# A change to a kernel

A Trainium2 kernel in raw Bass. Each change is traced through the code before it is run; then its result is given, and at the end why.

## The inputs

From the reference program:

~~~python
D_MODEL = 2048
BATCH = 1
SEQ = 256
DEPTH = 2
CTX_LEN = 256
GRID_W = 64
Q_BLOCK = 128
ROPE_THETA = 10000.0
EPS = 1e-6
GQA_HEADS = 8
GQA_KV_HEADS = 2
GQA_GROUP = GQA_HEADS // GQA_KV_HEADS
GQA_HEAD_DIM = 128
GQA_WIDTH = GQA_HEADS * GQA_HEAD_DIM
MLA_HEADS = 8
MLA_NOPE_DIM = 128
MLA_ROPE_DIM = 64
MLA_QK_DIM = MLA_NOPE_DIM + MLA_ROPE_DIM
MLA_V_DIM = 128
MLA_Q_RANK = 512
MLA_KV_RANK = 512
MLA_WIDTH = MLA_HEADS * MLA_V_DIM
D_MIX = GQA_WIDTH + MLA_WIDTH
IN_SIZES = (GQA_WIDTH, GQA_KV_HEADS * GQA_HEAD_DIM, GQA_KV_HEADS * GQA_HEAD_DIM, GQA_WIDTH,
            MLA_Q_RANK, MLA_KV_RANK, MLA_ROPE_DIM, MLA_WIDTH)
D_IN = GQA_WIDTH + 2 * GQA_KV_HEADS * GQA_HEAD_DIM + GQA_WIDTH + MLA_Q_RANK + MLA_KV_RANK + MLA_ROPE_DIM + MLA_WIDTH
DEPTH_2 = 1
CHUNK = 64
Q_BLOCK_2 = 2 * CHUNK
MIX_WIDTH = D_MODEL
ATTN_WIDTH = MIX_WIDTH // 2
ATTN_HEADS = 8
ATTN_HEAD_DIM = ATTN_WIDTH // ATTN_HEADS
LRU_WIDTH = MIX_WIDTH - ATTN_WIDTH
LRU_BLOCKS = 8
CONV_WIDTH = 4
def setup_inputs(seed=0):
    out = dict(first_inputs(seed))
    for name, value in second_inputs(seed + 1).items():
        if name != "x":
            out[name + "_2"] = value
    return out
def setup_inputs(seed=0):
    import zlib
    import numpy as np
    out = dict(_drawn_inputs(seed))
    spreads = {}
    factors = {'b_ada': 5.084,
     'norm_g': 8.0,
     'q_gain': 8.0,
     'k_gain': 8.0,
     'cq_gain': 8.0,
     'ckv_gain': 8.0,
     'conv_b_2': 3.819,
     'lru_b_a_2': 38.438,
     'lru_b_x_2': 8.0,
     'g_attn_out_2': 2.913,
     'g_lru_out_2': 3.094}
    for name, (base, spread) in spreads.items():
        noise = np.random.default_rng([zlib.crc32(name.encode()), seed]).standard_normal(out[name].shape)
        drawn = base * np.exp(spread * noise) if base else spread * noise
        out[name] = __import__('jax').numpy.asarray(drawn.astype(out[name].dtype))
    for name, factor in factors.items():
        out[name] = (out[name] * factor).astype(out[name].dtype)
    return out
~~~

## The kernel

This version passes the check below. Parts that the changes do not touch are left out, as marked.

~~~python
from contextlib import ExitStack
import numpy as np
import concourse.bass as bass
from concourse import mybir
F32 = mybir.dt.float32
F32R = mybir.dt.float32r
U32 = mybir.dt.uint32
ALU = mybir.AluOpType
ACT = mybir.ActivationFunctionType
AX_X = mybir.AxisListType.X
P = 128
D = 2048
DC = D // P
S = 256
# ... lines 15 to 17 left out
HEADS = 8
KV_HEADS = 2
HD = 128
ROPE_D = 64
RANK = 512
RC = RANK // P
SLOTS = 2
HALVES = 4
TILES = 16
PANEL = TILES * P
GRID_W = 64
# ... lines 29 to 31 left out
EARLY = 4
EARLY_STEPS = 2 * TOPK
EARLY_SLOTS = 3
DENSE_SLOTS = 4
# ... lines 36 to 42 left out
CTX, LAT = 0, 1
GQA_SCALE = float(HD) ** -0.5
MLA_SCALE = float(HD + ROPE_D) ** -0.5
COLS = {}
# ... lines 47 to 51 left out
    COLS[_name] = _n
    _n += _w
NCOLS = _n
CONSTS = {}
_n = 0
for _name, _w in (("cos", S), ("sin", S), ("cos2", S), ("sin2", S), ("swap", P), ("swap2", P),
                  ("ident", P), ("mask", P), ("iota", TOPK), ("token", 2 * HEADS)):
    CONSTS[_name] = _n
    _n += _w
NCONSTS = _n
# ... lines 62 to 70 stand in the diff
    panels = [(0, "ada", i) for i in range(DC)]
    for layer in range(DEPTH):
        first = (("k", 2), ("v", 2), ("kr", 1), ("q", 8)) if layer else (("q", 8), ("k", 2), ("v", 2), ("kr", 1))
        for kind, n in first + (("cq", 4), ("ckv", 4), ("g", 16), ("uqr", 1), ("uqn", 2), ("ukn", 2), ("uv", 2), ("out", DC)):
# ... lines 75 to 79 left out
    for kind, n in (("out", DC), ("pq", DC), ("pk", 1), ("u", N_EXP // P)):
        panels += [(2, kind, i) for i in range(n)]
    return panels
def build(nc, panels, ada, xin, cvec, cols_d, consts_d, bada_d, bf_d, peer_u, peer_v, out):
    plan = make_plan()
    ctx = ExitStack()
    with ctx:
        def sb(name, shape, dt=F32):
            return ctx.enter_context(nc.sbuf_tensor(name, shape, dt))
        def sem(name):
            return ctx.enter_context(nc.semaphore(name))
        psum = ctx.enter_context(nc.psum_tensor("psum", [P, 8, 512], F32))
        HL = 0
        HALF = DC * T2
        AR = HL + 2 * HALF
        RING = AR + 10752
        WHL = RING + SLOTS * PANEL
        ADAR = WHL + HALVES * PANEL
# ... lines 98 to 102 left out
        xstore = nc.dram_tensor("xstore", [P, DC * S], F32).ap()
        dots = nc.dram_tensor("dots", [N_EXP * S, 1], F32).ap()
        gstore = nc.dram_tensor("gstore", [P, DC * T2], F32).ap()
        def region(off, *shape):
            n = int(np.prod(shape))
            v = memh[:, off:off + n] if off < AR else memr[:, off - AR:off - AR + n]
            if len(shape) == 2:
                v = v.rearrange("p (a b) -> p a b", a=shape[0])
            if len(shape) == 3:
                v = v.rearrange("p (a b c) -> p a b c", a=shape[0], b=shape[1])
            return v
        def split_view(name, off, *shape):
            return nc.alloc_sbuf_tensor_at(name, [P] + list(shape), F32R, offset=(base_h if off < AR else base_r) + 4 * off)
        first_u = len(plan) - N_EXP // P
# ... lines 117 to 124 stand in the diff
        for j in range(37):
            slot_of[first_1 + j] = ((first_1 % SLOTS, (first_1 + 1) % SLOTS, SPARE)[j % 3])
        for j in range(37, first_2 - first_1):
            slot_of[first_1 + j] = (first_1 + j) % SLOTS
        use_of, holder_of, holder = [], [], {}
        for i, s_ in enumerate(slot_of):
# ... lines 131 to 140 left out
        h_hi, h_lo = split_view("h_hi", HL, DC, T2), split_view("h_lo", HL + HALF, DC, T2)
# ... lines 142 to 144 left out
        cols = sb("cols", [P, NCOLS])
        consts = sb("consts", [P, NCONSTS])
        bada = sb("bada", [P, N_ADA])
        bf = sb("bf", [P, 1])
        ones = sb("ones", [P, P])
        eps_t = sb("eps_t", [P, 1])
        mod = sb("mod", [P, N_ADA, 2])
        scl = sb("scl", [P, DC, 2])
        junk = sb("junk", [P, D], mybir.dt.bfloat16)
        sq = sb("sq", [P, 3, T2])
        root1 = junk[:, 0:2 * S].bitcast(F32)
        rt = region(WHL + (HALVES - 1) * PANEL // 2, 2, T2)
# ... lines 157 to 161 left out
        sc = sb("sc", [P, DC, 2])
        stat = sb("stat", [P, 3, 4])
        def col(name, i=0):
            return cols[:, COLS[name] + i:COLS[name] + i + 1]
# ... lines 166 to 171 stand in the diff
        x_in = [sem(f"x_in{i}") for i in range(2)]
        x_out = sem("x_out")
        adak_used = sem("adak_used")
        sc_ready = sem("sc_ready")
        adak_ready = sem("adak_ready")
        adak_row = sem("adak_row")
        adak_col = sem("adak_col")
# ... lines 179 to 184 left out
        xh_ready = sem("xh_ready")
        xl_ready = sem("xl_ready")
        modulated = sem("modulated")
# ... lines 188 to 190 left out
        scale_in = [sem(f"scale_in{i}") for i in range(SCALE_SLOTS)]
        shift_in = [sem(f"shift_in{i}") for i in range(SHIFT_SLOTS)]
        ada_used = sem("ada_used")
        out_full = sem("out_full")
        evac = {"V": sem("evac_dve"), "A": sem("evac_act")}
        sq_ready = sem("sq_ready")
        sq_used = sem("sq_used")
        rinv_ready = sem("rinv_ready")
        normed = sem("normed")
        mean_ready = sem("mean_ready")
        y_ready = sem("y_ready")
        y_split = sem("y_split")
        xn_ready = sem("xn_ready")
# ... lines 204 to 240 left out
        setup_done = sem("setup_done")
        stages = []
        totals = dict(out=0, V=0, A=0, N=0, sq=0, ms=0, swap=0, unit=0, head=0, xn=0, ada=0, xh=0, xl=0, md=0, half=0, gate=0)
        split_out = []
        split_of = {}
        outs = []
        ada_after = {}
        gate_slot, gate_use = [], []
        def stage(kind, **kw):
            st = dict(kind=kind, n0=dict(totals), k=len(stages), **kw)
            stages.append(st)
            return st
# ... lines 253 to 281 left out
        def norm(groups):
            st = stage("norm", groups=groups, engines=("pe", "act", "dve"), seam=bool(groups[0].get("summed")))
            for gr in groups:
                gr.update(sq0=totals["sq"], ms=totals["ms"], xn=totals["xn"])
                gr.update(md=totals["md"], xh=totals["xh"])
                if gr.get("summed"):
                    gr["summed"]["sums"] = gr
                totals["sq"] += len(gr["x"]) * (2 if "fused" in gr else 1)
                totals["ms"] += 2 if "fused" in gr else 1
                gr["xl"] = totals["xl"]
                if "hi" in gr:
                    totals["xl"] += len(gr["x"])
                    totals["xn"] += DC // 2 if gr.get("early") else len(gr["x"])
                    totals["xh"] += len(gr["x"])
                    totals["md"] += sum(not dve_modulates(gr, c) for c in range(DC)) if "streams" in gr else 0
            return st
# ... lines 298 to 344 left out
        X = region(AR, DC, T2)
        for layer in range(DEPTH):
            lo = 0 if layer == 0 else S
# ... lines 348 to 355 left out
            H = region(HL + HALF, DC, T2)
            G1 = region(HL + HALF // 2, 8, T2)
            G2 = region(AR + 6656, 8, T2)
            Y1 = region(HL + HALF, 8, T2)
            Y2 = q
            kn = region(HL + HALF // 2, 8, T2)
# ... lines 362 to 375 stand in the diff
                           "g": (None, lo)}[kind]
                o = dict(x=(h_hi[:, :, t0:T2], h_lo[:, :, t0:T2]), w=T2 - t0, eng="V" if t0 == 0 else "A", act=ACT.Copy)
                if kind == "g":
                    o.update(store=gstore[:, i * T2 + t0:i * T2 + T2], eng="A", act=ACT.Silu)
                else:
                    o["dst"] = (dst if kind == "kr" else dst[:, i, :])[:, t0:T2]
                turns = [dict(turn=[vT[:, b, P * t:P * t + P] for t in range(4)], after=[outs[-2], outs[-1]],
                              eng="VA"[b], dst=v[:, b, :, :], view="p (t d) -> p t d", act=ACT.Copy)
# ... lines 384 to 394 left out
            groups, made = of_q + of_k + of_kr, q_made + k_made + [range(kr0, kr0 + 1)]
            if layer:
                groups, made = of_k + of_kr + of_q, k_made + [range(kr0, kr0 + 1)] + q_made
# ... lines 398 to 462 left out
        X = X[:, :, S:T2]
        H = region(HL + DC * S, DC, S)
# ... lines 465 to 485 left out
        norm([dict(x=[X[:, c, :] for c in range(DC)], w=D, y=[H[:, c, :] for c in range(DC)], summed=summed, fused=True,
                   gain=[("final_g", c) for c in range(DC)], streams=[(slice(0, S), LAT)], a=ADA0[2], **halves)])
# ... lines 488 to 498 left out
        mix = gemm(g, 42, in2)
# ... lines 500 to 509 left out
        mixed = stage("mixed", engines=("pe", "act", "dve"))
        mix["groups"] = mixed["groups"] = []
        for first, gain in ((0, "g_attn"), (8, "g_lru")):
# ... lines 513 to 524 left out
        summed = gemm(g, DC, out2)
# ... lines 526 to 528 left out
        norm([dict(x=[X2[:, c, :] for c in range(DC)], w=D, y=[H2[:, c, :] for c in range(DC)],
                   streams=[(slice(0, S), LAT)], a=ADA0[2] + 3 * DC, summed=summed, **halves)])
# ... lines 531 to 536 left out
        add(queries, [dict(turn=[H2[:, 4 * b + j, 0:P] for j in range(4)], eng="VA"[b % 2], act=ACT.Copy,
                           dst=hx[:, 512 * b:512 * b + 512]) for b in range(4)])
# ... lines 539 to 557 left out
        st = gemm(g, N_EXP // P, dense)
# ... lines 559 to 564 left out
        final = stage("final", engines=("pe", "act", "dve"), sq0=totals["sq"])
        stage("store_out", x=X2, engines=("sp",))
        assert totals["ada"] == N_ADA - DC, totals
        for st in stages:
# ... lines 569 to 571 left out
            if st["kind"] == "norm" and "hi" in st["groups"][0]:
                nxt = next(s_ for s_ in stages[st["k"]:] if s_["kind"] == "gemm")
                st["next"], nxt["norm"] = nxt, st
                if st["groups"][0].get("summed"):
# ... lines 576 to 588 stand in the diff
            if me in ("act", "dve") and st.get("seam"):
                upto = 0
            if me != "sp" and "follows" in st or me == "pe" and "after_split" in st:
                upto = 0
            for e in ("pe", "act", "dve"):
                if e != me and ended(e, upto):
                    eng.wait_ge(done[e], ended(e, upto))
            n_in = [sum(s["kind"] == "load_x" and s["part"] == i for s in stages[:st["k"]]) for i in range(2)]
# ... lines 597 to 603 stand in the diff
            if n_out and me in ("act", "dve") and st["kind"] == "gemm":
                eng.wait_ge(x_out, 16 * n_out)
        def bank(n):
            return psum[:, n, :]
# ... lines 608 to 623 left out
        def sums_bank2(group):
            return bank(4 if group else 7)[:, 0:S]
        ROPE_SWAPS = (5, 7, 9, 11)
        ROPE_TURNS = (7, 9, 11, 13)
# ... lines 628 to 637 stand in the diff
                s_ = (i - first_u) % DENSE_SLOTS
                sp.dma_start(region(dense_at[s_], PANEL), panels[i]).then_inc(u_in[s_], 16)
            def load_panel(i):
                if slot_of[i] == SPARE:
                    sp.dma_start(spare, panels[i].rearrange("p (a b) -> p a b", b=S)).then_inc(w_in_s[SPARE], 16)
                    return
                sp.dma_start(raw_at(i, PANEL), panels[i]).then_inc(w_in_s[slot_of[i]], 16)
            def load_next(i):
                holder = holder_of[i]
                if holder is None:
                    if i >= first_2:
                        sp.wait_ge(ada_used, N_ADA - DC)
                    elif slot_of[i] == SPARE:
                        gr = stages_norm1["groups"][0]
                        sp.wait_ge(x_out, 16 * nout)
                        sp.wait_ge(xn_ready, gr["xn"] + len(gr["x"]))
# ... lines 654 to 658 left out
            for st in stages:
                if st["kind"] == "load_x" and st["k"] > 0:
# ... lines 661 to 666 left out
                    src = (xin if st["src"] == "xin" else xstore).rearrange("p (c t) -> p c t", c=DC)
                    c0 = 8 * st["part"]
                    src = src[:, c0:c0 + st["x"].shape[1], :]
                    dst = st["x"] if st["x"].shape[2] == src.shape[2] else st["x"][:, :, S:T2]
                    sp.dma_start(dst, src).then_inc(x_in[st["part"]], 16)
# ... lines 672 to 678 left out
                elif st["kind"] == "load_c2":
                    begin(sp, "sp", st)
                    sp.dma_start(cact[:, 0, :], cvec[2:3, :].broadcast_to([P, D])).then_inc(c2_in, 16)
                elif st["kind"] == "store_x":
                    begin(sp, "sp", st)
                    sp.dma_start(xstore.rearrange("p (c t) -> p c t", c=DC), st["x"][:, :, S:T2]).then_inc(x_out, 16)
                    nout += 1
                elif st["kind"] == "store_out":
                    for c in range(0, DC, 4):
# ... lines 688 to 705 stand in the diff
                    upto = min(max(gs) + 1 + ahead, first_u + SLOTS) if gs else nxt
                    if st.get("early"):
                        while nxt < len(plan):
                            if nxt == first_u + SLOTS:
# ... lines 710 to 715 left out
                            if nxt - DENSE_SLOTS >= first_u:
                                sp.wait_ge(lo_ready, split_of[nxt - DENSE_SLOTS]["half"] + 2)
# ... lines 718 to 764 left out
        vexp = small(TOPK)
        assert small_at[0] <= AR + 6144
        early_in = [sem(f"early_in{i}") for i in range(EARLY_SLOTS)]
        early_used = sem("early_used")
# ... lines 769 to 778 stand in the diff
                for i in range(per):
                    n = gr["sq0"] + per * p_ + i
                    pool.wait_ge(sq_ready, n + 1)
                    if p_ == 0:
                        pool.sem_inc(sq_used, 1)
                        continue
                    total = sq[:, 2, w * i:w * i + w]
                    if p_ > 1:
                        pool.wait_ge(sq_used, n - per + 1)
                    pool.tensor_tensor(total, total, sq[:, n % 2, 0:w], ALU.add).then_inc(sq_used, 1)
# ... lines 789 to 794 left out
            for n in range(DC, N_ADA - DC):
# ... lines 796 to 799 left out
                pool.wait_ge(ada_used, n - 1)
                pool.dma_start(adar[:, n % 2, :], ada[n]).then_inc(ada_in[n % 2], 16)
# ... lines 802 to 969 left out
        def pe_output(pe, o, chunks=None, split=None):
# ... lines 971 to 1006 left out
        def pe_stats(pe, gr, first=0, end=None):
            w = gr["x"][0].shape[-1]
            if gr["ms"] >= 2 and first == 0:
                pe.wait_ge(rinv_ready, gr["ms"] - 1)
            for j in range(first, len(gr["x"]) if end is None else end):
                n = gr["sq0"] + j
                pe.wait_ge(sq_ready, n + 1)
                pe.matmul(bank(4 + gr["ms"] % 2)[:, 0:w], ones[:, :], sq[:, n % 2, 0:w], start=j == 0,
                          stop=j == len(gr["x"]) - 1).then_inc(sq_used, 1)
# ... lines 1016 to 1079 left out
                        pe_squares2(pe, 0, c)
                if p_ >= LY0 + 6:
                    for c in range(3):
                        pe_squares2(pe, 1, 3 * (p_ - LY0 - 6) + c)
# ... lines 1084 to 1105 stand in the diff
                if not gr.get("early") and not gr.get("summed"):
                    pe_stats(pe, gr)
            for gr in gs:
                stats(gr)
        def pe_attend(pe, st):
            us = st["units"]
            def emptied(b):
                o = [o for o in st["follows"]["outs"] if o["bank"] == b][-1]
                pe.wait_ge(evac[o["eng"]], o["ev"] + 1)
            def score(u):
# ... lines 1116 to 1119 left out
                if "follows" in st and u is us[0]:
                    pe.wait_ge(roped, max(gr["sw"] for gr in st["follows"]["inside"] if "rope" in gr) + 1)
                    pe.wait_ge(normed, max(gr["ms"] for gr in st["follows"]["inside"]) + 1)
                    for e in ("V", "A"):
                        pe.wait_ge(evac[e], max(o["ev"] for o in st["follows"]["outs"] if o["eng"] == e and "gate" not in o) + 1)
# ... lines 1125 to 1168 left out
        def pe_final(pe, st):
            def squares(c):
                n = st["sq0"] + c
                pe.wait_ge(sq_ready, n + 1)
                pe.matmul(bank(4)[:, 0:S], ones[:, :], squares2[n % 4], start=c == 0, stop=c == DC - 1).then_inc(sq_used, 1)
# ... lines 1174 to 1186 left out
                    squares(2 * c2 - 4)
                    squares(2 * c2 - 3)
            for c in range(DC - 4, DC):
# ... lines 1190 to 1201 stand in the diff
        def raw_panel(g):
            if g < first_u:
                return spare if slot_of[g] == SPARE else raw_at(g, TILES, P), w_in_s[slot_of[g]], 16 * (use_of[g] + 1)
            n, s_ = divmod(g - first_u, DENSE_SLOTS)
# ... lines 1206 to 1221 left out
        def half_views(slot, m, i):
            hi, lo_ = w_hi[:, m % HALVES, :, :], w_lo[:, m % HALVES, :, :]
            if slot is spare:
                hi, lo_ = (w.rearrange("p (a b) w -> p a (b w)", b=2) for w in (hi, lo_))
# ... lines 1226 to 1239 left out
        def dve_half(dve, o, i):
            m = o["half"] + i
            dve.wait_ge(hi_ready, m + 1)
            a, hi, lo_ = half_views(raw_panel(o["g"])[0], m, i)
            dve.tensor_tensor(lo_, a, hi.bitcast(F32), ALU.subtract).then_inc(lo_ready, 1)
# ... lines 1245 to 1332 left out
        def act_squares(act, gr):
            for j, x in enumerate(gr["x"]):
                n = gr["sq0"] + j
                if n >= 2:
                    act.wait_ge(sq_used, n - 1)
                act.activation(sq[:, n % 2, 0:x.shape[-1]], x, ACT.Square).then_inc(sq_ready, 1)
        def act_roots(act, gr, chain):
            w = gr["x"][0].shape[-1]
            r1, r2 = root1[:, 0:w], gr["rt"][:, w:2 * w]
            act.wait_ge(normed, gr["ms"])
            act.wait_ge(sq_used, gr["sq0"] + 2 * len(gr["x"]))
            chain(act.activation(r1, bank(4 + gr["ms"] % 2)[:, 0:w], ACT.Ln, bias=eps_t[:, :], scale=1.0 / gr["w"]))
            act.activation(gr["rt"][:, 0:w], r1, ACT.Exp, scale=-1.0).then_inc(rinv_ready, 1)
# ... lines 1346 to 1348 left out
            act.activation(r2, r2, ACT.Exp, scale=-0.5).then_inc(rinv_ready, 1)
        def act_root(act, gr, chain):
            if "fused" in gr:
                act_roots(act, gr, chain)
                return
            act.wait_ge(sq_used, gr["sq0"] + len(gr["x"]))
            if gr["ms"] >= 2:
                act.wait_ge(normed, gr["ms"] - 1)
            w = gr["x"][0].shape[-1]
# ... lines 1358 to 1373 stand in the diff
                if not gr.get("early") and not gr.get("summed"):
                    act_squares(act, gr)
            def root(gr):
                if not gr.get("early"):
# ... lines 1378 to 1383 left out
            for gr in gs:
# ... lines 1385 to 1387 left out
                def rounded(c):
                    if "streams" in gr and not dve_modulates(gr, c):
                        act.wait_ge(modulated, gr["md"] + sum(not dve_modulates(gr, i) for i in range(c + 1)))
                    act.activation(gr["hi"][c], ys[c], ACT.Copy).then_inc(xh_ready, 1)
                if "streams" in gr and not gr.get("early"):
                    turned = None
                    for c, y in enumerate(ys):
                        act.wait_ge(xn_ready, gr["xn"] + c + 1)
                        if not dve_modulates(gr, c):
                            for s_, v_ in gr["streams"]:
                                ins = act.activation(y[:, s_], y[:, s_], ACT.Identity, bias=mod[:, gr["a"] + c, v_:v_ + 1],
                                                     scale=scl[:, c, v_:v_ + 1])
# ... lines 1400 to 1608 left out
        def act_peer(act, st, chain):
            def weigh(p):
# ... lines 1611 to 1615 left out
                for i, j in enumerate(PE_ROWS):
# ... lines 1617 to 1621 left out
                    act.activation(diags[:, q % DIAGS, :], ident, ACT.Identity,
                                   scale=late_coefs[:, m, j:j + 1]).then_inc(diag_ready, 1)
# ... lines 1624 to 1631 left out
        def act_final(act, st, chain):
            for b in range(4):
                act.activation(yacc[:, 1, 512 * b:512 * b + 512], bank(b), ACT.Copy).then_inc(fin_copied, 1)
            act.preload_act_table_set("natural_log_exp_and_others")
            for c in range(DC):
                n = st["sq0"] + c
                act.wait_ge(fin_taken, c + 1)
                if c >= 4:
                    act.wait_ge(sq_used, n - 3)
                act.activation(squares2[n % 4], X2[:, c, :], ACT.Square).then_inc(sq_ready, 1)
            act.wait_ge(sq_used, st["sq0"] + DC)
            chain(act.activation(fin_rinv, bank(4)[:, 0:S], ACT.Ln, bias=eps_t[:, :], scale=1.0 / D))
            act.activation(fin_rinv, fin_rinv, ACT.Exp, scale=-0.5).then_inc(fin_root, 1)
        @block.scalar
        def _(act):
            link = [0]
            def chain(ins):
                link[0] += 1
                ins.then_inc(act_link, 1)
# ... lines 1651 to 1666 stand in the diff
            a = n if n < DC else n + DC
            if n < DC:
                dve.wait_ge(shift_in[n % SHIFT_SLOTS], 16 * (n // SHIFT_SLOTS + 1))
                w = region(shift_at[n % SHIFT_SLOTS], D)
            else:
                dve.wait_ge(ada_in[n % 2], 16 * ((n - DC) // 2 + 1))
                w = adar[:, n % 2, :]
            both = a < ADA0[1] + 2 * DC
            for v_, m in ((0, CTX), (1, LAT)) if both else ((1 if a < ADA0[2] else 0, LAT),):
                chain(dve.tensor_tensor_reduce(junk[:, :], w, cact[:, v_, :], 1.0, 0.0, ALU.mult, ALU.add,
# ... lines 1677 to 1696 stand in the diff
                dve.scalar_tensor_tensor(scl[:, :, v_], mod[:, a:a + DC, v_], 1.0, cols[:, gc:gc + DC], ALU.add, ALU.mult)
        def dve_gemm(dve, st, chain):
            def part(o, i):
                dve_half(dve, o, i)
            def regained(i):
                x, c = st["regain"][i]
                if i in (0, DC // 2):
                    n_in = sum(s_["kind"] == "load_x" and s_["part"] == c // 8 for s_ in stages[:st["k"]])
                    dve.wait_ge(x_in[c // 8], 16 * n_in)
                chain(dve.scalar_tensor_tensor(x, x, col("final_g", c), root1[:, 0:S], ALU.mult, ALU.mult))
            def taken(o):
# ... lines 1708 to 1715 left out
                if o["eng"] == "V":
                    dve.wait_ge(out_full, o["n"] + 1)
                    b = bank(o["bank"])
                    if "resid" in o:
                        if "part" in o:
                            n_in = sum(s_["kind"] == "load_x" and s_["part"] == o["part"] for s_ in stages[:st["k"]])
                            dve.wait_ge(x_in[o["part"]], 16 * n_in)
# ... lines 1723 to 1777 left out
            def remainder(gr, j):
                dve.wait_ge(xh_ready, gr["xh"] + j + 1)
                dve.tensor_tensor(gr["lo"][j], gr.get("y", gr["x"])[j], gr["hi"][j].bitcast(F32),
                                  ALU.subtract).then_inc(xl_ready, 1)
# ... lines 1782 to 1787 left out
                    dve.tensor_tensor(r2, bank(4 + (gr["ms"] + 1) % 2)[:, 0:w], r, ALU.mult).then_inc(mean_ready, 1)
# ... lines 1789 to 1831 left out
                dve.tensor_scalar(sv[:, 1:2], sv[:, 0:1], -u["scale"], None, ALU.mult).then_inc(max_ready, 1)
# ... lines 1833 to 1841 left out
            def remainder(h):
                x, hi, lo_, n = st["split"][h]
                dve.wait_ge(xh_ready, n + 1)
                dve.tensor_tensor(lo_, x, hi.bitcast(F32), ALU.subtract).then_inc(y_split, 1)
# ... lines 1846 to 1899 left out
            def remainder(c):
                dve.wait_ge(xh_ready, gr["xh"] + c + 1)
                dve.tensor_tensor(m_lo[:, gr["first"] + c, :], Y[:, gr["first"] + c, :],
                                  m_hi[:, gr["first"] + c, :].bitcast(F32), ALU.subtract).then_inc(xl_ready, 1)
# ... lines 1904 to 2087 left out
        def dve_final(dve, st, chain):
            def added(b):
                dve.wait_ge(fin_copied, b + 1)
                y = yacc[:, 1, 512 * b:512 * b + 512]
                dve.tensor_tensor(y, bank(4 + b), y, ALU.add).then_inc(fin_added, 1)
            def taken(c2):
                dve.wait_ge(fin_turned, c2 + 1)
                for i in range(2):
                    c = 2 * c2 + i
                    dve.scalar_tensor_tensor(X2[:, c, :], bank(c2 % 4)[:, S * i:S * i + S],
                                             mod[:, ADA0[2] + 5 * DC + c, LAT:LAT + 1], X2[:, c, :],
                                             ALU.mult, ALU.add).then_inc(fin_taken, 1)
# ... lines 2100 to 2111 left out
        def _(dve):
            link = [0]
            def chain(ins):
                link[0] += 1
                ins.then_inc(dve_link, 1)
                dve.wait_ge(dve_link, link[0])
# ... lines 2118 to 2129 stand in the diff
    k = w.shape[0]
    return w[:, oc * P:oc * P + P].reshape(k // P, P, P).transpose(1, 0, 2)
def _rope_tables(dim):
    rows = S // GRID_W
# ... lines 2134 to 2138 left out
    c, s_ = np.cos(ang).T, np.sin(ang).T
    reps = P // dim
    return np.tile(np.concatenate([c, c]), (reps, 1)), np.tile(np.concatenate([-s_, s_]), (reps, 1))
def _consts():
# ... lines 2143 to 2145 left out
    c, s_ = _rope_tables(HD)
    put("cos", c), put("sin", s_)
    c, s_ = _rope_tables(ROPE_D)
# ... lines 2149 to 2158 left out
def _arrays(i):
# ... lines 2160 to 2164 left out
    panels = []
    for layer in range(DEPTH):
        w = f["w_in"][layer]
        part = {n: w[:, a:b] for n, (a, b) in c1.items()}
# ... lines 2169 to 2177 left out
        for _, kind, n in [p for p in make_plan() if p[0] == layer]:
# ... lines 2179 to 2189 left out
    part = {"q": w[:, 0:1024], "k": w[:, 1024:2048], "v": w[:, 2048:3072], "f": np.tile(w[:, 3072:3080], (1, 16)),
            "lx": w[:, 3080:4104], "ly": w[:, 4104:5128], "out": f["w_out_2"][0], "pq": f["peer_w_q_2"][0]}
    for _, kind, n in [p for p in make_plan() if p[0] == 2]:
# ... lines 2193 to 2197 left out
        elif kind == "u":
            group, part = divmod(n, 4)
            u = f["peer_u_2"][0][512 * group:512 * group + 512].reshape(512, DC, P).transpose(2, 1, 0)
            panels.append(u[:, 4 * part:4 * part + 4, :])
        else:
            panels.append(_panel(part[kind], out_chunk(n) if kind == "out" else n))
# ... lines 2204 to 2209 stand in the diff
    cvec = np.stack([f["c_ctx"], f["c"][0], f["c_2"][0]])
    cols = np.zeros((P, NCOLS), np.float32)
    for name, a in (("norm_g", f["norm_g"]), ("final_g", f["final_g"]), ("q_gain", f["q_gain"]), ("k_gain", f["k_gain"]), ("cq_gain", f["cq_gain"]),
# ... lines 2213 to 2219 left out
    return dict(panels=panels, ada=ada, xin=xin, cvec=cvec, cols=cols, consts=_consts(), bada=bada,
                bf=np.tile(f["b_f_2"].reshape(HEADS, 1), (P // HEADS, 1)), peer_u=f["peer_u_2"][0], peer_v=f["peer_v_2"][0])
# ... lines 2222 to 2235 left out
~~~

## The check

Each version is built for the chip and then run in the instruction-level simulator with its race detector on. The run must end, and the outputs must be finite and agree with the reference within bounds. A version can fail by a data race, a semaphore race, a deadlock, NaN or inf, wrong values, a read of memory that it has not written, or a refusal by the build. The simulator fills memory that was never written with NaN and refuses most reads of bytes that still belong to an earlier tile. The race detector takes semaphore waits and drains, with what follows from them, as order. Queue order serves between TensorE's matmuls and transposes, except in the row-tile case below; on another engine it does not order a compute instruction's write after an earlier compute instruction's read, whatever the distance. It also counts as data races, when nothing orders them, two engines on one PSUM bank and 32-partition quadrant, reads included; two matmuls from different row tiles of one tiling mode into one bank and quadrant; and two Pool instructions in which different Q7 cores both read or both write the same 16 partitions, the cores being counted from each operand's start partition. A wait on an engine's compute instruction covers its earlier compute instructions. Most reads of SBUF or PSUM bytes last written under another tensor's name are refused, padding included.

## Change 1, to the kernel above

~~~diff
--- before.py
+++ after.py
@@ -62,9 +62,11 @@
 ADA = [3 * DC] * DEPTH + [6 * DC]
 ADA0 = [0, 3 * DC, 6 * DC]
 N_ADA = sum(ADA)
-X_AFTER = 4
+X_PARTS = 4
 SCALE_SLOTS = 5
-SHIFT_SLOTS = 4
+SHIFT_SLOTS = 3
+DOTTED = DC - 2
+ROW_AT = (9, 12)
 def out_chunk(i):
     return (i + DC // 2) % DC
 def make_plan():
@@ -117,8 +119,9 @@
         first_2 = next(i for i, p in enumerate(plan) if p[0] == 2)
         ring_at = [RING, RING + PANEL, ADAR, ADAR + PANEL, CACT, CACT + PANEL]
         dense_at = [RING, RING + PANEL, AR + 6144, CACT + D]
-        scale_at = [HL + D * (1 + i) for i in range(SCALE_SLOTS)]
-        shift_at = [ADAR, ADAR + D, HL + 6 * D, HL + 7 * D]
+        scale_at = [HL + D * i for i in range(SCALE_SLOTS)]
+        shift_at = [ADAR, ADAR + D, HL + 5 * D]
+        row_at_ = [HL + 6 * D, HL + 7 * D]
         slot_of = [None] * DC + [i % SLOTS if i < first_2 else (i - first_2 + SLOTS) % len(ring_at) for i in range(DC, first_u)]
         first_1 = next(i for i, p in enumerate(plan) if p[0] == 1)
         SPARE = len(ring_at)
@@ -166,6 +169,14 @@
         def con(name, w):
             return consts[:, CONSTS[name]:CONSTS[name] + w]
         ident = con("ident", P)
+        cols_in = sem("cols_in")
+        x0_in = [sem(f"x0_in{i}") for i in range(X_PARTS)]
+        scl_ready = sem("scl_ready")
+        shift_rows_in = [sem(f"shift_rows_in{i}") for i in range(2)]
+        shift_row = sem("shift_row")
+        shift_copied = sem("shift_copied")
+        shift_col = sem("shift_col")
+        scale_row = sem("scale_row")
         const_in = sem("const_in")
         cvec_in = sem("cvec_in")
         cvec_ready = sem("cvec_ready")
@@ -362,14 +373,15 @@
             vm = region(HL + HALF + HALF // 2, 8, 4, P)
             both = ((slice(0, S), CTX), (slice(S, T2), LAT))
             if layer == 0:
-                stage("load_x", x=X, src="xin", part=0, engines=("sp",))
-                stage("mods", chunks=DC, engines=("pe", "act", "dve"))
-                totals["ada"] += DC
-            stage("scale", g="norm_g", gi=layer * DC, a=ADA0[layer], streams=(CTX, LAT), engines=("dve",), seam=layer > 0)
-            norm([dict(x=[X[:, c, :] for c in range(DC)], w=D, y=[(H if layer else X)[:, c, :] for c in range(DC)],
-                       hi=[h_hi[:, c, :] for c in range(DC)], lo=[h_lo[:, c, :] for c in range(DC)],
-                       streams=both, a=ADA0[layer], early=layer == 0,
-                       summed=layer and summed)])
+                opening = stage("first", x=X, hi=h_hi, lo=h_lo, streams=both, engines=("pe", "act", "dve"))
+                opening["groups"] = [dict(x=[X[:, c, :] for c in range(DC)], w=D, sq0=0, ms=0, xl=0, rt=sq[:, 2, :])]
+                for name, n in (("ada", DC), ("sq", DC), ("ms", 1), ("xh", DC), ("xl", DC), ("md", DC // 2), ("xn", DC // 2)):
+                    totals[name] += n
+            else:
+                stage("scale", g="norm_g", gi=layer * DC, a=ADA0[layer], streams=(CTX, LAT), engines=("dve",), seam=True)
+                norm([dict(x=[X[:, c, :] for c in range(DC)], w=D, y=[H[:, c, :] for c in range(DC)],
+                           hi=[h_hi[:, c, :] for c in range(DC)], lo=[h_lo[:, c, :] for c in range(DC)],
+                           streams=both, a=ADA0[layer], summed=summed)])
             def in_proj(p, at, q=q, k=k, vT=vT, v=v, kr=kr, cq=cq, ckv=ckv, lo=lo):
                 _, kind, i = p
                 dst, t0 = {"q": (q, lo), "k": (k, 0), "v": (vT, 0), "kr": (kr, 0), "cq": (cq, lo), "ckv": (ckv, 0),
@@ -576,13 +588,16 @@
                     st["groups"][0]["summed"]["feeds"] = nxt
                 st["groups"][0]["rt"] = sq[:, 2, :]
                 nxt["ahead"], nxt["paired"] = 4, True
-                if st["groups"][0].get("early"):
-                    stages[st["k"] - 2]["next"] = nxt
-        early = [gr for st in stages if st["kind"] == "norm" for gr in st["groups"] if gr.get("early")]
+        opened = next(s_ for s_ in stages if s_["kind"] == "gemm")
+        opening["next"], opened["norm"], opened["ahead"] = opened, opening, 4
+        opened["opened"], opened["paired"] = True, True
         stages_norm1 = next(st for st in stages if st["kind"] == "norm" and st["groups"][0]["a"] == ADA0[1])
         def ended(e, k):
             return sum(e in s["engines"] for s in stages[:k])
         def begin(eng, me, st):
+            if "opened" in st and me != "sp":
+                eng.wait_ge(const_in, 32)
+                return
             upto = st["norm"]["k"] if me == "pe" and "norm" in st else st.get("after", st["k"])
             if "upto" in st and (me == "pe" or me in ("act", "dve") and "choose" in st):
                 upto = st["upto"]
@@ -597,7 +612,7 @@
             n_out = sum(s["kind"] == "store_x" for s in stages[:st["k"]])
             n_g = sum(s["kind"] == "load_g" for s in stages[:st["k"]])
             for i in range(2):
-                if n_in[i] and (st["kind"] == "norm" and me in ("dve", "act") or st["kind"] == "mods" and me == "act"):
+                if n_in[i] and (st["kind"] == "norm" and me in ("dve", "act")):
                     eng.wait_ge(x_in[i], 16 * n_in[i])
             if n_g and me == "dve" and st["kind"] == "attend":
                 st["gates_in"] = 16 * n_g
@@ -628,10 +643,8 @@
         block = ctx.enter_context(nc.Block())
         @block.sync
         def _(sp):
-            sp.dma_start(cols[:, :], cols_d).then_inc(const_in, 16)
-            sp.dma_start(consts[:, :], consts_d).then_inc(const_in, 16)
-            sp.dma_start(bada[:, :], bada_d).then_inc(const_in, 16)
-            sp.dma_start(bf[:, :], bf_d).then_inc(const_in, 16)
+            sp.dma_start(cols[:, :], cols_d).then_inc(cols_in, 16)
+            sp.dma_start(bada[:, :], bada_d).then_inc(cols_in, 16)
             last_out = {o["g"]: o["n"] + 1 for o in outs if o["g"] is not None}
             nxt, nout = 0, 0
             def load_u(i):
@@ -688,18 +701,21 @@
                         sp.wait_ge(fin_scaled, c + 4)
                         sp.dma_start(out.rearrange("p (c t) -> p c t", c=DC)[:, c:c + 4, :], st["x"][:, c:c + 4, :]).then_inc(x_out, 16)
                         nout += 1
-                elif st["kind"] == "mods":
-                    while nxt < DC:
-                        if nxt >= SCALE_SLOTS:
-                            sp.wait_ge(adak_used, nxt - SCALE_SLOTS + 1)
-                        sp.dma_start(region(scale_at[nxt % SCALE_SLOTS], PANEL), panels[nxt]).then_inc(scale_in[nxt % SCALE_SLOTS], 16)
-                        nxt += 1
-                        if nxt == DC - 4:
-                            for i in range(SLOTS):
-                                load_panel(DC + i)
-                        if nxt == X_AFTER:
-                            sp.dma_start(stages[0]["x"], xin.rearrange("p (c t) -> p c t", c=DC)).then_inc(x_in[0], 16)
-                    nxt += SLOTS
+                elif st["kind"] == "first":
+                    per = DC // X_PARTS
+                    for i in range(X_PARTS):
+                        sp.dma_start(st["x"][:, per * i:per * i + per, :],
+                                     xin.rearrange("p (c t) -> p c t", c=DC)[:, per * i:per * i + per, :]).then_inc(x0_in[i], 16)
+                    for kc in range(DC):
+                        if kc >= SCALE_SLOTS:
+                            sp.wait_ge(adak_used, kc - SCALE_SLOTS + 1)
+                        sp.dma_start(region(scale_at[kc % SCALE_SLOTS], PANEL), panels[kc]).then_inc(scale_in[kc % SCALE_SLOTS], 16)
+                        if kc == 3:
+                            sp.dma_start(consts[:, :], consts_d).then_inc(const_in, 16)
+                            sp.dma_start(bf[:, :], bf_d).then_inc(const_in, 16)
+                        if kc in (8, 11):
+                            load_panel(DC + (kc - 8) // 3)
+                    nxt = DC + SLOTS
                 elif st["kind"] == "gemm":
                     gs = [o["g"] for o in st["outs"] if o["g"] is not None]
                     ahead = len(ring_at) if max(gs, default=0) + 1 >= first_2 else SLOTS
@@ -769,10 +785,14 @@
         held, held_dve = sem("held"), sem("held_dve")
         @block.gpsimd
         def _(pool):
-            for a in range(DC):
+            pool.wait_ge(x0_in[1], 16)
+            for a in range(DOTTED):
                 if a >= SHIFT_SLOTS:
                     pool.wait_ge(ada_used, a - SHIFT_SLOTS + 1)
                 pool.dma_start(region(shift_at[a % SHIFT_SLOTS], D), ada[a]).then_inc(shift_in[a % SHIFT_SLOTS], 16)
+                if a in (5, 7):
+                    i = (a - 5) // 2
+                    pool.dma_start(region(row_at_[i], D), ada[DOTTED + i]).then_inc(shift_rows_in[i], 16)
             def add_squares(st, p_):
                 gr = st["sums"]
                 w, per = gr["x"][0].shape[-1], 2 if "fused" in gr else 1
@@ -1084,22 +1104,43 @@
         def pe_mixed(pe, st):
             for c in (6, 7):
                 pe_squares2(pe, 1, c)
-        ada_row = region(HL, D)[0:2, :]
-        def pe_mods(pe, st):
-            gr, = early
+        ada_row = region(AR + 8192, D + S)[0:2, :]
+        SHIFT_ROW, SHIFT_TURNED, TURNED = 5, 6, (7, 4, 5, 6)
+        def pe_first(pe, st):
+            gr, = st["groups"]
             pe.wait_ge(sc_ready, 1)
             for kc in range(DC):
                 pe.wait_ge(scale_in[kc % SCALE_SLOTS], 16 * (kc // SCALE_SLOTS + 1))
                 for b in range(4):
                     ins = pe.matmul(bank(b)[0:2, :], sc[:, kc, :], region(scale_at[kc % SCALE_SLOTS] + 512 * b, 512),
                                     start=kc == 0, stop=kc == DC - 1)
-                ins.then_inc(adak_used, 1)
-                if 5 <= kc < 9:
-                    pe_stats(pe, gr, 4 * kc - 20, 4 * kc - 16)
-            pe.wait_ge(adak_row, 4)
-            for c in range(DC):
-                ins = pe.transpose(bank(6)[:, 2 * c:2 * c + 2], ada_row[:, P * c:P * c + P], ident[0:2, 0:2])
-            ins.then_inc(adak_col, 1)
+                    if kc == DC - 1:
+                        ins.then_inc(scale_row, 1)
+                if kc < DC - 1:
+                    ins.then_inc(adak_used, 1)
+                if 2 <= kc < 6:
+                    pe_stats(pe, gr, 4 * kc - 8, 4 * kc - 4)
+                if kc in ROW_AT:
+                    i = ROW_AT.index(kc)
+                    pe.wait_ge(shift_rows_in[i], 16)
+                    for j in range(8):
+                        ins = pe.matmul(bank(SHIFT_ROW)[0:2, 0:S], sc[:, 8 * i + j, :], region(row_at_[i], 8, S)[:, j, :],
+                                        start=i == 0 and j == 0, stop=i == 1 and j == 7)
+                    if i == 1:
+                        ins.then_inc(shift_row, 1)
+            pe.wait_ge(const_in, 32)
+            pe.wait_ge(shift_copied, 1)
+            for c in range(2):
+                ins = pe.transpose(bank(SHIFT_TURNED)[:, 2 * c:2 * c + 2], ada_row[:, D + P * c:D + P * c + P], ident[0:2, 0:2])
+            ins.then_inc(shift_col, 1)
+            for b in range(4):
+                pe.wait_ge(adak_row, b + 1)
+                if b == 3:
+                    pe.wait_ge(ada_used, DC)
+                for c in range(4):
+                    ins = pe.transpose(bank(TURNED[b])[:, 2 * c:2 * c + 2], ada_row[:, 512 * b + P * c:512 * b + P * c + P],
+                                       ident[0:2, 0:2])
+                ins.then_inc(adak_col, 1)
         def pe_norm(pe, st):
             gs = st["groups"]
             def stats(gr):
@@ -1190,12 +1231,11 @@
                 squares(c)
         @block.tensor
         def _(pe):
-            pe.wait_ge(const_in, 64)
             pe.wait_ge(setup_done, 3)
             for st in stages:
                 if "pe" in st["engines"]:
                     begin(pe, "pe", st)
-                    {"gemm": pe_mix if "mix" in st else pe_gemm, "mixed": pe_mixed, "norm": pe_norm, "mods": pe_mods, "attend": pe_attend, "peer": pe_peer, "final": pe_final}[st["kind"]](pe, st)
+                    {"gemm": pe_mix if "mix" in st else pe_gemm, "mixed": pe_mixed, "norm": pe_norm, "first": pe_first, "attend": pe_attend, "peer": pe_peer, "final": pe_final}[st["kind"]](pe, st)
                     pe.drain().then_inc(done["pe"], 1)
         lam_t = sb("lam_t", [P, 2, 8])
         fm = sb("fm", [P, S])
@@ -1358,16 +1398,36 @@
             r = gr.get("rt", rt[:, gr["ms"] % 2, :])[:, 0:w]
             chain(act.activation(r, bank(4 + gr["ms"] % 2)[:, 0:w], ACT.Ln, bias=eps_t[:, :], scale=1.0 / gr["w"]))
             act.activation(r, r, ACT.Exp, scale=-0.5).then_inc(rinv_ready, 1)
-        def act_mods(act, st, chain):
+        def act_first(act, st, chain):
             act.preload_act_table_set("natural_log_exp_and_others")
-            for gr in early:
-                act_squares(act, gr)
-                act_root(act, gr, chain)
+            gr, = st["groups"]
+            for c in range(DC):
+                if c % (DC // X_PARTS) == 0:
+                    act.wait_ge(x0_in[c // (DC // X_PARTS)], 16)
+                if c >= 2:
+                    act.wait_ge(sq_used, c - 1)
+                act.activation(sq[:, c % 2, :], gr["x"][c], ACT.Square).then_inc(sq_ready, 1)
+            act_root(act, gr, chain)
             for j in range(4):
                 act_half(act, st["next"]["outs"][j // 2], j % 2)
-            act.wait_ge(adak_used, DC)
+            act.wait_ge(shift_row, 1)
+            act.activation(ada_row[:, D:D + S], bank(SHIFT_ROW)[0:2, 0:S], ACT.Copy).then_inc(shift_copied, 1)
             for b in range(4):
+                act.wait_ge(scale_row, b + 1)
                 act.activation(ada_row[:, 512 * b:512 * b + 512], bank(b)[0:2, :], ACT.Copy).then_inc(adak_row, 1)
+            act.wait_ge(y_ready, DC)
+            act.wait_ge(ada_used, DC)
+            for c in range(DC):
+                x = st["x"][:, c, :]
+                if c % 2:
+                    act.wait_ge(xn_ready, c // 2 + 1)
+                else:
+                    act.wait_ge(scl_ready, 2 * (c // 4) + 2)
+                    for s_, v_ in st["streams"]:
+                        ins = act.activation(x[:, s_], x[:, s_], ACT.Identity, bias=mod[:, c, v_:v_ + 1], scale=scl[:, c, v_:v_ + 1])
+                    ins.then_inc(modulated, 1)
+                    act.wait_ge(modulated, c // 2 + 1)
+                act.activation(st["hi"][:, c, :], x, ACT.Copy).then_inc(xh_ready, 1)
         def act_norm(act, st, chain):
             gs = st["groups"]
             def squares(gr):
@@ -1651,16 +1711,16 @@
                 act.wait_ge(act_link, link[0])
             for i in range(2):
                 act.dma_start(cact[:, i, :], cvec[i:i + 1, :].broadcast_to([P, D])).then_inc(cvec_in, 16)
+            act.wait_ge(setup_done, 3)
             act.wait_ge(cvec_in, 32)
             act.activation(cact, cact, ACT.Silu).then_inc(cvec_ready, 1)
-            act.wait_ge(setup_done, 3)
-            act.wait_ge(const_in, 64)
+            act.wait_ge(cols_in, 32)
             act.activation(sc[:, :, :].rearrange("p a b -> p (a b)"), cols[:, COLS["cvec"]:COLS["cvec"] + 2 * DC],
                            ACT.Silu).then_inc(sc_ready, 1)
             for st in stages:
                 if "act" in st["engines"]:
                     begin(act, "act", st)
-                    {"gemm": act_mix if "mix" in st else act_gemm, "mixed": act_mixed, "norm": act_norm, "mods": act_mods, "attend": act_attend,
+                    {"gemm": act_mix if "mix" in st else act_gemm, "mixed": act_mixed, "norm": act_norm, "first": act_first, "attend": act_attend,
                      "peer": act_peer, "final": act_final}[st["kind"]](act, st, chain)
                     act.drain().then_inc(done["act"], 1)
         def ada_chunk(dve, n, chain):
@@ -1677,20 +1737,55 @@
                                                mod[:, a, m:m + 1]))
             ns = slice(0, 2) if both else slice(1, 2)
             dve.tensor_scalar(mod[:, a, ns], mod[:, a, ns], bada[:, a:a + 1], None, ALU.add).then_inc(ada_used, 1)
-        def dve_mods(dve, st, chain):
-            for a in range(st["chunks"]):
+        def dve_first(dve, st, chain):
+            gr, = st["groups"]
+            dve.wait_ge(cvec_ready, 1)
+            def remainder(c):
+                dve.wait_ge(xh_ready, c + 1)
+                dve.tensor_tensor(st["lo"][:, c, :], st["x"][:, c, :], st["hi"][:, c, :].bitcast(F32),
+                                  ALU.subtract).then_inc(xl_ready, 1)
+            def modulate(c):
+                x = st["x"][:, c, :]
+                for s_, v_ in st["streams"]:
+                    ins = dve.tensor_scalar(x[:, s_], x[:, s_], scl[:, c, v_:v_ + 1], mod[:, c, v_:v_ + 1], ALU.mult, ALU.add)
+                ins.then_inc(xn_ready, 1)
+            def scales(b):
+                cs, g0 = slice(DC + 4 * b, DC + 4 * b + 4), COLS["norm_g"] + 4 * b
+                dve.wait_ge(adak_col, b + 1)
+                chain(dve.tensor_tensor(mod[:, cs, :], bank(TURNED[b])[:, 0:8].rearrange("p (c s) -> p c s", s=2),
+                                        bada[:, cs].unsqueeze(2).broadcast_to([P, 4, 2]), ALU.add))
+                for v_ in (CTX, LAT):
+                    ins = dve.scalar_tensor_tensor(scl[:, 4 * b:4 * b + 4, v_], mod[:, cs, v_], 1.0, cols[:, g0:g0 + 4],
+                                                   ALU.add, ALU.mult).then_inc(scl_ready, 1)
+            for a in range(DOTTED):
                 ada_chunk(dve, a, chain)
-                if a >= DC - 4:
-                    for gr in early:
-                        dve.wait_ge(rinv_ready, gr["ms"] + 1)
-                        r = gr["rt"]
-                        for c in range(4 * (a - DC + 4), 4 * (a - DC + 5)):
-                            dve.tensor_tensor(gr["y"][c], gr["x"][c], r, ALU.mult).then_inc(y_ready, 1)
-                if a >= DC - 4:
-                    dve_half(dve, st["next"]["outs"][(a - DC + 4) // 2], a % 2)
-            dve.wait_ge(adak_col, 1)
-            dve.tensor_tensor(mod[:, DC:2 * DC, :], bank(6)[:, 0:2 * DC].rearrange("p (c s) -> p c s", s=2),
-                              bada[:, DC:2 * DC].unsqueeze(2).broadcast_to([P, DC, 2]), ALU.add)
+                if a == 5:
+                    dve.wait_ge(rinv_ready, 1)
+                if 5 <= a < 13:
+                    for c in range(2 * a - 10, 2 * a - 8):
+                        dve.tensor_tensor(gr["x"][c], gr["x"][c], gr["rt"], ALU.mult).then_inc(y_ready, 1)
+                if a >= DOTTED - 4:
+                    j = a - DOTTED + 4
+                    dve_half(dve, st["next"]["outs"][j // 2], j % 2)
+            dve.wait_ge(y_ready, DC)
+            dve.sem_inc(normed, 1)
+            dve.wait_ge(shift_col, 1)
+            dve.tensor_tensor(mod[:, DOTTED:DC, :], bank(SHIFT_TURNED)[:, 0:4].rearrange("p (c s) -> p c s", s=2),
+                              bada[:, DOTTED:DC].unsqueeze(2).broadcast_to([P, 2, 2]), ALU.add).then_inc(ada_used, 2)
+            dve.wait_ge(ada_used, DC)
+            for b in range(4):
+                scales(b)
+                if b == 0:
+                    dve.wait_ge(scl_ready, 2)
+                    modulate(1)
+                if b == 1:
+                    dve.wait_ge(scl_ready, 4)
+                    modulate(3)
+            dve.wait_ge(scl_ready, 8)
+            for c in range(DC):
+                remainder(c)
+                if c % 2 == 1 and c + 4 < DC:
+                    modulate(c + 4)
         def dve_scale(dve, st, chain):
             a, gc = st["a"] + DC, COLS[st["g"]] + st["gi"]
             for v_ in st["streams"]:
@@ -2118,12 +2213,11 @@
             dve.memset(ones[:, :], 1.0).then_inc(setup_done, 1)
             dve.memset(eps_t[:, :], EPS).then_inc(setup_done, 1)
             dve.memset(one_t[:, :], 1.0).then_inc(setup_done, 1)
-            dve.wait_ge(const_in, 64)
-            dve.wait_ge(cvec_ready, 1)
+            dve.wait_ge(cols_in, 32)
             for st in stages:
                 if "dve" in st["engines"]:
                     begin(dve, "dve", st)
-                    {"mods": dve_mods, "scale": dve_scale, "mixed": dve_mixed, "gemm": dve_mix if "mix" in st else dve_gemm, "norm": dve_norm, "attend": dve_attend,
+                    {"first": dve_first, "scale": dve_scale, "mixed": dve_mixed, "gemm": dve_mix if "mix" in st else dve_gemm, "norm": dve_norm, "attend": dve_attend,
                      "peer": dve_peer, "final": dve_final}[st["kind"]](dve, st, chain)
                     dve.drain().then_inc(done["dve"], 1)
 def _panel(w, oc):
@@ -2204,6 +2298,9 @@
     panels = np.stack([p.reshape(P, PANEL) for p in panels])
     ada = np.concatenate([np.ascontiguousarray(w.T).reshape(-1, P, D) for w in
                           (f["w_ada"][0][:, :D], f["w_ada"][0][:, 2 * D:], f["w_ada"][1], f["w_ada_2"][0])])
+    rows = f["w_ada"][0][:, DOTTED * P:D].reshape(2, 8, P, S)
+    for i in range(2):
+        ada[DOTTED + i] = rows[i].transpose(1, 0, 2).reshape(P, D)
     bada = np.concatenate([f["b_ada"].reshape(-1), f["b_ada_2"].reshape(-1)]).reshape(N_ADA, P).T
     x = np.concatenate([f["ctx"][0], f["x"][0]], axis=0)
     xin = x.T.reshape(DC, P, T2).transpose(1, 0, 2).reshape(P, DC * T2)
~~~

### Trace

1. Hunks in order.
   - Constants: `SHIFT_SLOTS` becomes 3, `X_PARTS` 4, `DOTTED` 14, `ROW_AT` (9, 12).
   - Staging addresses `scale_at` and the third slot of `shift_at` move inside HL; `row_at_` is added there.
   - Twelve semaphores are added.
   - Layer 0's load_x, mods, scale and norm become one stage, "first", with hand-written totals.
   - `begin` gets an early return for the first gemm.
   - SP splits the const loads and the X load; Pool loads 14 shift chunks and two row blocks.
   - `pe_first`, `act_first` and `dve_first` use banks 0-7 and `ada_row` at AR+8192.
   - The host overwrites ada[14] and ada[15].

2. Addresses. D=2048 and HALF=16·512=8192=4D, so HL..AR is 8D. Scale slots take 0..5D, the third shift slot 5D..6D, rows 6D..8D: disjoint and within the region. X takes AR..AR+8192. `ada_row` takes AR+8192..AR+10496, below RING=AR+10752. No space grows. The slots are read as memh; h_hi and h_lo are written under their own names before being read so.

3. Does slot reuse hold? Shift chunk a waits `ada_used` ≥ a-2: chunk 3 waits 1, chunk 13 waits 11. The reader waits `16 * (n // SHIFT_SLOTS + 1)`: for n=13, slot 1, value 80, the fifth DMA of that slot. `ada_used` sits on the tensor_scalar behind chained reductions, so the read has ended. Scale panel kc waits kc-4 at `adak_used`; the last, kc=15, waits 11. PE gives 15 increments. Each slot has its own semaphore and at most one DMA in flight.

4. Do the first engines close a cycle? PE asks for squares at kc=2..5, with j ranges 0-3, 4-7, 8-11, 12-15. ACT makes them from X parts that SP issues before any panel. DVE stops at a=5 for `rinv_ready` 1, which needs `sq_used` 16, given at kc=5. Pool's row 0 follows a=5, needing `ada_used` 3; row 1 follows a=7, needing 5. DVE supplies both before its stop. PE's waits at kc=9 and 12 are therefore met. Panels 16 and 17 are issued at kc=8 and 11, needing `adak_used` 4 and 7, so ACT's halves 0-3 and DVE's halves at a=10..13 proceed.

5. The tail: PE waits `shift_copied`; ACT makes it after `shift_row` (kc=12). PE gives `shift_col`, DVE raises `ada_used` from 14 to 16, and PE's b=3 waits 16. ACT's four `adak_row` copies, behind the shift copy, add only waits on `scale_row`. No cycle there.

6. PSUM banks. Statistics go to bank 4 (ms=0), the shift row to bank 5. PE writes bank 4 again for b=1 after `adak_row` 2, and ACT's Ln read of bank 4 precedes that copy. Bank 5 for b=2 follows `adak_row` 3, after ACT's shift copy. Bank 6 for b=3 follows `ada_used` 16, which the DVE read of bank 6 posts. Bank 7 is fresh. ACT reads bank b only after `scale_row` b+1; the Trainium skill's TensorE page says matmuls complete in program order. The shift-row group in bank 5 stays open from kc=9 to 12, with no other write there to clear its bits.

7. X in place. ACT squares read X; DVE multiplies after `rinv_ready`, behind all squares. ACT's even chunks wait `y_ready` 16, `ada_used` 16 and scl_ready 2, 4, 6, 8, then wait `modulated` before rereading. DVE's odd chunks: modulate(1) after scl_ready 2, modulate(3) after 4, the rest after 8. In the final loop c=1,3,..,11 give 5,7,..,15, so eight `xn_ready` increments in order. ACT at c=1 waits 1, at c=7 waits 4, at c=15 waits 8. DVE's remainder(1) waits `xh_ready` 2, needing only xn 1; remainder(11) needs xn 6, made after remainder(7). No deadlock.

8. Totals: xn 8, md 8, xh 16, xl 16, sq 16, ms 1 and ada 16 equal the increments made. `normed` gets one, after `y_ready` 16, matching ms=1. `x_in` no longer carries the first load, and its counts come from load_x stages, so removing that stage keeps them equal.

9. Are h_hi and h_lo written over unread staging? ACT writes hi after `scale_row` 4 and `shift_row`, so PE has read all panels and rows. DVE writes lo after adak_col 4 and its own chained shift reads. Pool's later ada[16] waits `ada_used` 15, met only at 16, so ADAR slots are free.

10. The early `begin` return drops waits on `done`. Could ACT or DVE evacuate over live X, or PE overwrite banks 4-7? An output needs every lo chunk; `xl_ready` follows all DVE scale reads, and `out_full` follows PE, so evacuation is ordered behind every X read. The lines of `pe_gemm` that take these waits are left out; the group supplies `xl=0` for them. ACT's first `xh_ready` also follows its bank 0-3 copies.

11. Const waits. PE waits `const_in` 32 before using `ident`; DVE waits `cols_in` 32 before bada and cols; ACT likewise before `sc`; `eps_t` is covered by `setup_done`, and all three engines wait `const_in` 32 at the gemm.

12. Values. `rows` is w_ada[0][:, 1792:2048] as (2, 8, 128, 256); block i, sub-block j multiplies sc chunk 8i+j, so the contraction index matches. The result has two partitions by 256, turned into chunks 14 and 15, and bada is added. Scale keeps (1 + mod)·norm_g per four chunks. The product x·rinv, then scale and shift, is the former arithmetic.

13. Operand legality. `tensor_tensor` takes one PSUM input; transposes have in [2,128] and out [128,2]. `then_inc(ada_used, 2)` is unusual: the Trainium skill's overview speaks of compute semaphores stepping by 1, which makes this a small build risk. Semaphores grow by eleven net; the total cannot be formed.

14. Weighing: no fault is found in printed lines. The riskiest access is PE's reuse of banks 4-6 for the turned scales, closed by `adak_row` and `pe.wait_ge(ada_used, DC)`. Next is the shortened `begin`, which leans on left-out waits. The forecast is a pass.

Verdict before the run: it passes the check (chance of passing: 77 in 100).

### Result

The version passed the check. It also gave the right result on a Trainium2 chip.

## Why change 1 passed

A near version deadlocked:

~~~text
DeadlockException: Deadlock detected!
simulate(): machine quiescent with 56 timeline(s) still parked — deadlock:
  core 0 I-1083: parked on SemWait { wait: SyncWait { sync_type: semaphore, id: 157, ant_name: Some("ada_used"), wait_mode: sem_ge_imm, wait_value: Some(113), wait_reg: None }, receive_overhead_ns: 8 }
  core 0 I-20230: parked on SemWait { wait: SyncWait { sync_type: semaphore, id: 135, ant_name: Some("modulated"), wait_mode: sem_ge_imm, wait_value: Some(17), wait_reg: None }, receive_overhead_ns: 8 }
[cut]
~~~

From that version to this one:

~~~diff
--- before.py
+++ after.py
@@ -376,5 +376,5 @@
                 opening = stage("first", x=X, hi=h_hi, lo=h_lo, streams=both, engines=("pe", "act", "dve"))
                 opening["groups"] = [dict(x=[X[:, c, :] for c in range(DC)], w=D, sq0=0, ms=0, xl=0, rt=sq[:, 2, :])]
-                for name, n in (("ada", DC), ("sq", DC), ("ms", 1), ("xh", DC), ("xl", DC), ("md", DC), ("xn", DC // 2)):
+                for name, n in (("ada", DC), ("sq", DC), ("ms", 1), ("xh", DC), ("xl", DC), ("md", DC // 2), ("xn", DC // 2)):
                     totals[name] += n
             else:
~~~

The place most easily broken is the hand-written table of totals for the new stage, since later waits are absolute numbers built on it. `act_first` runs `ins.then_inc(modulated, 1)` only in the `else` branch of `if c % 2:`, that is for the 8 even chunks. DVE's `modulate(c)` makes the other 8 and posts `xn_ready`. The line `("md", DC // 2), ("xn", DC // 2)` books exactly 8 of each.

The near version booked `("md", DC)`, 16. The next norm with streams takes `gr.update(md=totals["md"], xh=totals["xh"])`, and `rounded` waits `act.wait_ge(modulated, gr["md"] + sum(...))`. With 16 booked, its first wait is 17, the value in the message: `ant_name: Some("modulated")`, `wait_value: Some(17)`. The semaphore then stood at 8 plus what ACT had added in that norm, still below 17, and ACT, parked, could add no more; the line that posts it there is left out. In this version the wait is 9.

The rule comes from the code and the message: a booked total must equal the increments made. The `ada_used` wait for 113 fits Pool's `pool.wait_ge(ada_used, n - 1)` at n=114, likely starved by the stall downstream. The message does not name the engines.

The trace in hindsight. Step 8 decided it: "xn 8, md 8, xh 16, xl 16" equals the increments, and md is the very number that the near version got wrong. Step 7's trace of the odd and even chunks supplies the count of eight. 

Step 10 rested on left-out lines of `pe_gemm` for the shortened `begin`. Step 13 left two doubts: `then_inc(ada_used, 2)`, against the Trainium skill's overview that compute semaphores step by 1, and the semaphore total, 12 added less one `shift_in`. The build, the simulator run and the correct chip result settle both for this kernel, and show no failure from the shortened `begin`. Step 8 did not say which later wait would hang if md were wrong.

To carry over. When a change replaces stages whose totals were computed by stages with hand-written ones, and splits work between engines, count each engine's increments per semaphore and compare them with the booked number that later waits add to.
